# A change to a kernel

A Trainium2 kernel in raw Bass. Each change is traced through the code before it is run; then its result is given, and at the end why.

## The inputs

From the reference program:

~~~python
D_MODEL = 1024
BATCH = 1
SEQ = 256
DEPTH = 2
MEM_LEN = 256
EPS = 1e-6
Q_BLOCK = 128
A_HEADS = 8
A_QK_DIM = 64
A_V_DIM = 2 * A_QK_DIM
A_WIDTH = A_HEADS * A_V_DIM
B_WIDTH = D_MODEL // 2
CONV_W = 3
C_HEADS = 12
C_DIM = 128
C_WIDTH = C_HEADS * C_DIM
X_HEADS = 4
X_DIM = 128
X_WIDTH = X_HEADS * X_DIM
EVEN_MIX = A_WIDTH + B_WIDTH + X_WIDTH
ODD_MIX = C_WIDTH + X_WIDTH
EVEN_IN = 4 * A_WIDTH + 4 * B_WIDTH + 2 * X_WIDTH
ODD_IN = 4 * C_WIDTH + C_HEADS + 2 * X_WIDTH
DEPTH_2 = 1
GRID_W = 64
CTX_LEN = 256
HEAD_DIM = 64
ATTN_HEADS = 8
ATTN_KV_HEADS = 2
GQA_GROUP = ATTN_HEADS // ATTN_KV_HEADS
RET_HEADS = 8
ATTN_WIDTH = ATTN_HEADS * HEAD_DIM
KV_WIDTH = ATTN_KV_HEADS * HEAD_DIM
RET_WIDTH = RET_HEADS * HEAD_DIM
MIX_WIDTH = ATTN_WIDTH + RET_WIDTH
IN_PROJ_WIDTH = ATTN_WIDTH + 2 * KV_WIDTH + 4 * RET_WIDTH
FFN_HIDDEN = -(-8 * D_MODEL // (3 * 256)) * 256
N_MOD = 6
QBLOCK = 128
RET_CHUNK = 128
ROPE_BASE = 10000.0
ATTN_SCALE = HEAD_DIM ** -0.5
def setup_inputs(seed=0):
    out = dict(first_inputs(seed))
    for name, value in second_inputs(seed + 1).items():
        if name != "x":
            out[name + "_2"] = value
    return out
def setup_inputs(seed=0):
    import zlib
    import numpy as np
    out = dict(_drawn_inputs(seed))
    spreads = {}
    factors = {'e_norm_g': 3.112,
     'e_a_q_norm_g': 8.0,
     'e_a_k_norm_g': 8.0,
     'e_a_out_norm_g': 7.789,
     'e_b_conv_b': 8.0,
     'e_x_q_norm_g': 8.0,
     'e_x_k_norm_g': 8.0,
     'e_mem_norm_g': 8.0,
     'o_norm_g': 8.0,
     'o_c_q_norm_g': 8.0,
     'o_c_k_norm_g': 8.0,
     'o_x_q_norm_g': 8.0,
     'o_x_k_norm_g': 8.0,
     'o_mem_norm_g': 8.0,
     'g_post_mix_2': 200.0,
     'g_pre_ffn_2': 86.31,
     'g_post_ffn_2': 190.879,
     'q_norm_g_2': 64.0,
     'k_norm_g_2': 64.0,
     'ctx_2': 3.382,
     'c_ctx_2': 3.86,
     'b_mod_2': 8.0,
     'g_pre_mix_2': 8.0,
     'ret_decay_fwd_2': 8.0,
     'ret_decay_bwd_2': 8.0}
    for name, (base, spread) in spreads.items():
        noise = np.random.default_rng([zlib.crc32(name.encode()), seed]).standard_normal(out[name].shape)
        drawn = base * np.exp(spread * noise) if base else spread * noise
        out[name] = __import__('jax').numpy.asarray(drawn.astype(out[name].dtype))
    for name, factor in factors.items():
        out[name] = (out[name] * factor).astype(out[name].dtype)
    return out
~~~

## The kernel

This version passes the check below. Parts that the changes do not touch are left out, as marked.

~~~python
import math
from contextlib import ExitStack
import numpy as np
import concourse.bass as bass
from concourse import mybir
F32 = mybir.dt.float32
F32R = mybir.dt.float32r
ACT = mybir.ActivationFunctionType
ALU = mybir.AluOpType
AX = mybir.AxisListType
P = 128
D = 1024
T = 256
NT = T // P
KT = D // P
CW = 512
# ... lines 17 to 30 left out
def constants():
# ... lines 32 to 39 left out
    pos = np.arange(T).reshape(NT, P).T.astype(np.float32)
    parts["expo"] = np.concatenate([pos + 1, T - pos, T - 1 - pos, pos], axis=1)
    at, out = 0, []
# ... lines 43 to 46 left out
    first = np.concatenate(out, axis=1)
# ... lines 48 to 57 left out
    return first, ret, np.ascontiguousarray(np.concatenate([cc, ss], axis=1))
# ... lines 59 to 65 left out
        self.kind, self.on, self.free = kind, {}, {}
        self.panel, self.sub, self.h, self.src, self.dst, self.waits = panel, sub, h, src, dst, waits
# ... lines 68 to 70 left out
        self.what, self.after, self.rows, self.chunk, self.u, self.ctx = what, after, rows, chunk, u, ctx
        self.prev, self.mod_read, self.bias_done, self.which, self.mod_sb = prev, mod_read, bias_done, which, mod_sb
        self.v_evac, self.g, self.rope_done, self.qfb, self.prev_o = v_evac, g, rope_done, qfb, prev_o
        self.qkT_sb, self.m_ready, self.am_ready, self.ret_sb = qkT_sb, m_ready, am_ready, ret_sb
        self.gate_ready, self.first, self.sq_ready = gate_ready, first, sq_ready
# ... lines 76 to 78 left out
        self.w, self.col, self.ncols, self.src, self.orient, self.kts = w, col, ncols, src, orient, kts
# ... lines 80 to 82 left out
        self.first, self.last = first, last
        self.pair, self.by_k = None, None
# ... lines 85 to 90 left out
        self.gain, self.rows, self.part, self.base, self.kT_sb = gain, rows, part, base, kT_sb
# ... lines 92 to 94 left out
class Plan:
    def __init__(self):
        self.steps = []
        self.count = {}
# ... lines 99 to 101 left out
        self.src = {}
        self.tile_ready = {}
        self.later = {}
        self.pos = 0
# ... lines 106 to 109 left out
        self.chunks = []
        self.pending = {}
        self.put_off = []
    def tick(self, st, *names):
        for n in names:
            self.count[n] = self.count.get(n, 0) + 1
            st.on[n] = self.count[n]
        if "ms_ready" in names and st.kind != "pv":
            st.ms_before, self.stat_ms = self.stat_ms, st.on["ms_ready"]
    def step(self, kind, **kw):
        st = Step(kind, **kw)
        self.steps.append(st)
        return st
    def uses(self, st, bank, by):
        st.free[bank] = self.busy.get(bank)
        self.busy[bank] = (by, st.on[by])
    def next_acc(self, st, by):
        st.acc = self.acc_uses % 2
# ... lines 128 to 130 left out
    def panel(self, w, col, ncols, src, evac, orient="tok", kts=KT, opened=False, order=None, put_off=False, heads_first=False, **kw):
# ... lines 132 to 156 left out
    def parts(self, pan, first, end):
        subk = PAIRK if pan.orient == "pair" else SUBK
        for k0 in range(first, end, subk):
            nk = min(subk, end - k0)
            first = pan.done == 0
# ... lines 162 to 205 left out
    def at(self, pos, make, rank=0):
        self.later.setdefault(max(pos, self.pos), []).append((rank, len(self.steps), make))
# ... lines 208 to 214 left out
        st = self.step("rows_norm", src=src, dst=dst, waits=waits, both=both, summed=summed)
# ... lines 216 to 223 left out
    def transposed(self, norm, key, scale, bias=None, pos=None, banks=("s0", "s1", "tp", "o")):
# ... lines 225 to 243 left out
        def after(make):
# ... lines 245 to 249 left out
        st = self.step("rows_T0", xn=xn, ready=ready[0])
# ... lines 251 to 269 left out
        a.pair, b.pair = "first", a
# ... lines 271 to 274 left out
        st = self.step("mix_rows", part=t, summed=ends, which=which, mod_sb=mod_sb)
# ... lines 276 to 282 left out
        st = self.step("mix_add", part=rows.part, first=rows)
# ... lines 284 to 286 left out
        st = self.step("row_stat", part=add.part, first=add)
# ... lines 288 to 291 left out
        st = self.step("row_scale", part=stat.part, first=stat)
        self.tick(st, "rows_ready", "rows_act")
        return st
    def head(self, h, pos, gap=4):
# ... lines 296 to 342 left out
        def due(at, make, rank=0):
# ... lines 344 to 352 left out
    def grouped(self, pos, q, lat):
        units = [Unit(n) for n in range(8)]
        def scores(x):
# ... lines 356 to 412 left out
    def residual(self):
        return [(n, self.count[n]) for n in ("resid_done", "post_done") if n in self.count]
    def load(self, what, after=0, rows=0):
        st = self.step("load", what=what, after=after, rows=rows)
        self.tick(st, "loaded_" + what)
        return st
    def mod(self, pos, chunk, ctx=False, gap=2):
        pos = max(pos, self.pos)
# ... lines 421 to 427 stand in the diff
        def out():
# ... lines 429 to 436 stand in the diff
        if chunk in GATE_CHUNKS:
            self.summed[chunk] = done
# ... lines 439 to 444 stand in the diff
            self.tick(st, "gate_ps", "gate_sb")
            self.uses(st, "tp", "gate_sb")
            self.chunks.append(chunk)
        self.at(max(pos, self.pos), rows, 2)
def make_plan(stop=None):
    pl = Plan()
# ... lines 451 to 457 left out
    st = pl.norm_rows("g0", "g0", ("loaded_x0", 16), ("loaded_x1", 16), both=True)
# ... lines 459 to 469 left out
    for chunk in range(4):
# ... lines 471 to 492 left out
    st = pl.step("conv", gate=ev.on["gate_ready"])
    pl.tick(st, "ytmp_ready", "yhi_ready", "y_ready")
    for k in range(8, 12):
        pl.tile_ready[k] = st.on["y_ready"]
# ... lines 497 to 503 left out
    st = pl.norm_rows("h", "gates", both=True, summed=outs)
# ... lines 505 to 507 left out
    pl.tile_ready = {}
    W = "o_w_in"
    pl.panel(W, 6144, 12, "x", "forget", "row")
    def forget_turn():
        st = pl.step("forget_turn")
        pl.tick(st, "forget_ps", "forget_in")
        pl.uses(st, "o", "forget_in")
        pl.step("forget_log")
    pl.at(pl.pos, forget_turn)
    def forget_sum():
        st = pl.step("forget_sum")
# ... lines 519 to 524 stand in the diff
    for chunk in (6, 7, 8, 9, *GATE_CHUNKS[:2]):
        m = pl.mod(m, chunk)
    pl.panel(W, 6668, CW, "x", "gate", "col", tile=12)
# ... lines 528 to 537 stand in the diff
            assert not pl.pending["g2"]
            pl.load("ctx", after=pl.count["o_ps"])
            pl.load("rope", after=pl.count["o_ps"])
# ... lines 541 to 543 left out
        evs.append(pl.panel(W, 3072 + CW * g, CW, "x", "copy", dst=(buf, 2)))
# ... lines 545 to 551 left out
        b = heads("C", buf, evs, b, 4, 4 * g, gap=3 if g == 2 else 4, rows=masked)
        pl.panel(W, 4608 + CW * g, CW, "x", "gate", "col", tile=4 * g)
    assert not pl.pending["g0"]
    pl.load("post_mix", after=pl.count["o_ps"], rows=pl.count["rt_ps"])
    assert m <= pl.pos + 4, (m, pl.pos)
    pl.gate_row(pl.pos + 6, 4)
    pl.gate_row(pl.pos + 9, 5)
    V = "w_in_2"
# ... lines 560 to 569 stand in the diff
    if stop == 2:
        pl.flush()
        pl.step("store")
        return finish(pl)
    pl.load("ret", after=pl.count["o_ps"])
    st = pl.norm_rows("h", "gates", both=True, summed=[o.panel.ev for o in outs])
    pl.step("decays")
    pl.panel(V, 1280, CW, "side", "copy", dst=("g2", 0))
# ... lines 578 to 582 left out
    pl.tile_ready = {}
# ... lines 584 to 586 left out
    def ctx_state():
        st = pl.step("ctx_state", v_evac=v_evac)
# ... lines 589 to 601 left out
    def gqa_kT():
        st = pl.step("gqa_kT", ready=[("rope_done", lat.on["rope_done"])])
# ... lines 604 to 626 left out
    pl.tile_ready = {}
    pl.pair_last()
    rows, add, stat, scaled = {}, {}, {}, {}
    rows[0] = pl.mix_rows(outs, 0, 0, pl.count["gate_sb"])
    add[0] = pl.mix_add(rows[0])
    rows[1] = pl.mix_rows(outs, 1, 0, pl.count["gate_sb"])
# ... lines 633 to 660 left out
def retention(pl, rq, pos):
    ready = [("rope_done", rq[1].on["rope_done"]), ("v_evac", rq[2].on["v_evac"])]
    turned, queries, scores, out = {}, {}, {}, {}
    def ret_q():
        st = pl.step("ret_q", rope_done=pl.count["rope_done"])
# ... lines 666 to 686 left out
        st = pl.step("ret_norm", half=half, ret_sb=pl.count["ret_sb"])
# ... lines 688 to 690 left out
        st = pl.step("ret_out", half=half, gate_ready=pl.gated[4])
# ... lines 692 to 699 left out
        pl.at(pos + n, lambda n=n: beside(n))
        if n % 2 == 0 and n > 0:
            pl.at(pos + n, lambda n=n: ret_norm(n // 2 - 1), 2)
# ... lines 703 to 709 stand in the diff
        if st.kind == "split":
            out.append(st)
            held = [(n - 1, kind, x) for n, kind, x in held]
        rest = []
        for n, kind, x in held:
            needed = st.kind not in PASSABLE and not (st.kind == "rows_norm" and not st.both) \
                or (st.kind in ("PT", "oT") and x.h and x.h is st.h)
# ... lines 717 to 731 left out
        elif st.kind in ("evac_normrope", "conv") or (st.kind == "evac_rope" and not st.panel.put_off) \
# ... lines 733 to 735 left out
def finish(pl):
# ... lines 737 to 744 left out
    for st in pl.steps:
# ... lines 746 to 757 left out
    for st in out:
# ... lines 759 to 767 left out
        elif st.kind == "mod":
            if st.part == 0:
                mod_load = Load(len(raws), "w_mod", st.u * RAWK * P, RAWK, st.chunk * CW, CW, None)
                raws.append(mod_load)
            st.raw = mod_load
            st.raw.read = ("mod_read", st.on["mod_read"])
# ... lines 774 to 780 stand in the diff
forget_sb forget_ps logf_ready logf_e cum_ps cum_sb cum_sb2 cum_out rows_in mask0 mask1
gq_ps gq_sb gs_ps g_max g_exp g_p gPT_ps gPT_sb go_ps
kfb_ready state_ps state_sb kT_ps kT_sb qfb_ready m_arg m_exp m_ready am_ready ret_sb ret_mid rn_ready
post_done t0_done mcol_done cols_ps cols_sb gains_ready lam_in lam_exp tanh_c lg_exp dec_arg dec_exp setup_pool gate_ps gate_sb logf_a
taps_done dve_chain act_chain pool_chain stored""".split()
def program(nc, w, out, stop=None):
    first_c, ret_c, rope_c = constants()
    pl = make_plan(stop)
    ctx = ExitStack()
    with ctx:
        place = [(nc.sbuf_base + 31) // 32 * 32]
        def sb(name, shape, dtype=F32, at=None):
# ... lines 793 to 814 left out
        gates = sb("gates", [P, 16, T])
        h_res = sb("h_res", [P, NT, D])
        pbuf = sb("pbuf", [P, 768])
# ... lines 818 to 823 stand in the diff
        negcum = sb("negcum", [P, 4, T])
# ... lines 825 to 830 stand in the diff
        cst = sb("cst", [P, nfirst])
        rows1, rows2 = macc[:, 0, 0:P], macc[0:9, 0, P:2 * P]
        cols = sb("cols", [P, P + 9])
# ... lines 834 to 837 left out
        modc = sb("modc", [P, 2, 48])
# ... lines 839 to 858 left out
        ident = const("ident")
        ones = const("tri", P, 2 * P)
# ... lines 861 to 867 left out
        kfb = gflat[:, 2048:4096].rearrange("p (t h f d) -> p t h f d", t=NT, h=8, f=2)
# ... lines 869 to 884 left out
        tp = ctx.enter_context(nc.psum_tensor("tp", [P, CW], F32))
        opsum = ctx.enter_context(nc.psum_tensor("opsum", [P, CW], F32))
        S = {n: ctx.enter_context(nc.semaphore(n)) for n in SEMS}
# ... lines 888 to 918 left out
        def _(sp):
            for t in range(NT):
                sp.dma_start(rows_of["g0"][:, t, :], w["x"][0, t * P:(t + 1) * P, :]).then_inc(S[f"loaded_x{t}"], 16)
            for r in pl.raws:
# ... lines 923 to 925 left out
                src = w[r.w][r.row:r.row + r.nk * P, r.col:r.col + r.ncols].rearrange("(k p) n -> p k n", p=P)
# ... lines 927 to 929 left out
            for t in range(NT):
                sp.wait_ge(S[name], pl.count[name] - (t == 0 and name == "post_done"))
# ... lines 932 to 936 left out
        def _(pe):
            mm, tr = nc.tensor.matmul, nc.tensor.transpose
            def wait(pair):
                if pair:
                    pe.wait_ge(S[pair[0]], pair[1])
# ... lines 942 to 961 left out
            def sub(st):
# ... lines 963 to 976 left out
                    tok_tile(s.pair, 1).then_inc(S["sub_done"], 1)
# ... lines 978 to 1002 left out
                last.then_inc(S["sub_done"], 1)
            def setup(st):
                pe.wait_ge(S["loaded_rows"], 16 * 3)
                tr(tp[:, 0:P], rows1, ident)
                mm(tp[:, P:P + 9], rows2, ident[0:9, 0:9], is_transpose=True).then_inc(S["cols_ps"], 1)
            def rows_T(st):
                wait(st.free[st.bank])
                for pair in st.ready:
                    wait(pair)
# ... lines 1012 to 1018 left out
            def rows_T0(st):
                for b in ("s0", "s1", "tp", "o"):
                    wait(st.free[b])
# ... lines 1022 to 1031 left out
            def qkT_(st):
                h = st.h
                wait(st.free["tp"])
                for pair in h.ready:
                    wait(pair)
# ... lines 1037 to 1042 left out
            def scores(st):
                h = st.h
                pe.wait_ge(S["qkT_sb"], st.qkT_sb)
                for b in h.banks:
                    wait(st.free[b])
# ... lines 1048 to 1059 left out
            def PT(st):
                h = st.h
                pe.wait_ge(S["p_ready"], st.p_ready)
                wait(st.free["tp"])
# ... lines 1064 to 1070 left out
            def pv(st):
                h = st.h
                pe.wait_ge(S["PT_sb"], st.PT_sb)
                wait(st.free["o"])
                for pair in h.ready:
                    wait(pair)
# ... lines 1077 to 1085 left out
                else:
                    mm(opsum[:, 0:T], v[:, 0, :], ptb[:, 0:T], start=True, stop=False)
                    last = mm(opsum[:, 0:T], v[:, 1, :], ptb[:, T:2 * T], start=False, stop=True)
                last.then_inc(S["o_ps"], 1)
            def oT(st):
                pe.wait_ge(S["on_ready"], st.on_ready)
                wait(st.free["tp"])
                tr(tp[:, 0:P], ytok[:, 0:P], ident)
                tr(tp[:, P:T], ytok[:, P:T], ident).then_inc(S["oT_ps"], 1)
# ... lines 1095 to 1106 stand in the diff
                mm(tp[:, :], ones, macc[:, st.chunk % 2, :], start=True, stop=True).then_inc(S["gate_ps"], 1)
            def forget_turn(st):
                pe.wait_ge(S["forget_sb"], 1)
                wait(st.free["o"])
                for t in range(NT):
                    last = tr(opsum[:, 12 * t:12 * t + 12], cumT[:, t * P:(t + 1) * P], ident[0:12, 0:12])
                last.then_inc(S["forget_ps"], 1)
            def forget_sum(st):
                pe.wait_ge(S["logf_ready"], st.on["logf_ready"])
                wait(st.free["o"])
# ... lines 1117 to 1123 left out
            def ctx_state(st):
                pe.wait_ge(S["kfb_ready"], 4)
                pe.wait_ge(S["v_evac"], st.v_evac)
                wait(st.free["o"])
# ... lines 1128 to 1133 left out
            def g_q(st):
                for pair in st.ready:
                    wait(pair)
                wait(st.free[("tp", "o")[st.half]])
# ... lines 1138 to 1144 left out
            def g_scores(st):
# ... lines 1146 to 1148 left out
                for b in ("s0", "s1"):
                    wait(st.free[b])
# ... lines 1151 to 1154 left out
            def g_PT(st):
                x = st.h
                pe.wait_ge(S["g_p"], x.norm.on[("g_p0", "g_p")[st.part]])
                wait(st.free["tp"])
# ... lines 1159 to 1161 left out
            def g_pv(st):
                x = st.h
                pe.wait_ge(S["gPT_sb"], st.PT_sb)
                wait(st.free.get("o"))
                for pair in st.ready:
                    wait(pair)
# ... lines 1168 to 1173 left out
            def gqa_kT(st):
                for pair in st.ready:
                    wait(pair)
                wait(st.free["tp"])
# ... lines 1178 to 1180 left out
            def ret_T(st):
                wait(st.free["tp"])
                for pair in st.ready:
                    wait(pair)
                for i in (0, 1):
                    src = grp("g1", i).rearrange("p (t n) -> p t n", t=NT)
# ... lines 1187 to 1189 left out
            def ret_T2(st):
                wait(st.free["tp"])
# ... lines 1192 to 1196 left out
            def ret_scores(st):
                pe.wait_ge(S["qkT_sb"], st.qkT_sb)
                wait(st.free["s0"])
                wait(st.free["s1"])
# ... lines 1201 to 1205 left out
            def ret_pv(st):
                pe.wait_ge(S["am_ready"], st.am_ready)
                pe.wait_ge(S["qkT_sb"], st.qkT_sb)
                wait(st.free["o"])
# ... lines 1210 to 1218 left out
            def ret_out(st):
                pe.wait_ge(S["rn_ready"], st.on["rn_ready"])
                wait(st.free["tp"])
                for k in range(2):
                    for t in range(NT):
                        kk = 2 * st.half + k
# ... lines 1225 to 1231 stand in the diff
            for st in pl.steps:
                if st.kind in does:
                    does[st.kind](st)
        @block.scalar
        def _(act):
# ... lines 1237 to 1239 left out
            act.dma_start(macc[:, 0, 0:P], w["vec_rows"][0:P, :]).then_inc(S["loaded_rows"], 16)
            act.dma_start(cst[:, 0:n_id], w["const_first"][:, 0:n_id]).then_inc(S["loaded_rows"], 16)
            act.dma_start(macc[0:9, 0, P:2 * P], w["vec_rows"][P:P + 9, :]).then_inc(S["loaded_rows"], 16)
# ... lines 1243 to 1245 left out
            def wait(pair):
                if pair and pair[1] > 0:
                    act.wait_ge(S[pair[0]], pair[1])
            def link(ins):
                chain[0] += 1
                ins.then_inc(S["act_chain"], 1)
                act.wait_ge(S["act_chain"], chain[0])
# ... lines 1253 to 1256 left out
            def before_squares(st):
                wait(("ms_ready", st.ms_before))
                wait(st.free["scr"])
# ... lines 1260 to 1265 left out
            def split(st):
                s = st.sub
                raw_wait(act, s.raw)
                if s.i >= SPLIT_SLOTS:
                    act.wait_ge(S["sub_done"], s.i - SPLIT_SLOTS + 1)
                n = s.panel.ncols
                nc.scalar.copy(slab(whi, s.i % SPLIT_SLOTS, 0, s.nk, n),
                               slab(raw, s.raw.i % RAW_SLOTS, s.koff, s.nk, n)).then_inc(S["hi_ready"], 1)
# ... lines 1274 to 1289 left out
            def rows_T(st):
# ... lines 1291 to 1299 left out
                wait(("mcol_done", st.ready_cols))
                b = scale_cols(st.bias)
                tmp = scr[:, st.q % 2 * CW:st.q % 2 * CW + CW].rearrange("p (k t) -> p k t", t=T)
                for dst in (hi, tmp):
                    if dst is tmp:
                        wait(st.free["scr"] if st.q == 0 else ("rt_lo", st.on["rt_lo"] - 2))
# ... lines 1306 to 1310 left out
            def rows_Tk(st):
# ... lines 1312 to 1316 left out
                wait(("mcol_done", st.ready_cols))
                f(hi, x, ACT.Identity, scale=a, bias=b)
                if k == 0:
                    wait(st.free["scr"])
# ... lines 1321 to 1323 left out
            def mix_rows(st):
                for i, x in enumerate(st.summed):
                    if st.part == 0:
                        wait(("t0_done", x.on["t0_done"]))
                        wait(st.free["scr"])
                    else:
                        act.wait_ge(S["sub_done"], x.done)
# ... lines 1331 to 1333 left out
            def row_stat(st):
                wait(("post_done", st.first.on["post_done"]))
                wait(st.free["scr"])
                f(scr[:, :], h_res[:, st.part, :], ACT.Square, accum_out=stat(st, 0)[:, 0:1]).then_inc(S["sq_ready"], 1)
            def row_scale(st):
                wait(("rstd_ready", st.first.on["rstd_ready"]))
                f(rows_of["gates"][:, st.part, CW:D], h_res[:, st.part, CW:D], ACT.Copy, scale=stat(st.first, 2)[:, 0:1])\
                    .then_inc(S["rows_act"], 1)
            def evac_resid(st):
                wait(st.free["scr"])
# ... lines 1344 to 1371 left out
            def conv(st):
# ... lines 1373 to 1379 left out
            def forget_sum(st):
                wait(("cum_sb", 1))
                nc.scalar.mul(cumT, opsum[0:12, 64:64 + T], -1.0).then_inc(S["cum_sb2"], 1)
            def qkT_(st):
# ... lines 1384 to 1388 left out
                f(qkT[:, 1, :], tp[:, T:2 * T], ACT.Copy).then_inc(S["qkT_sb"], 1)
# ... lines 1390 to 1405 left out
            def PT(st):
# ... lines 1407 to 1409 left out
                nc.scalar.copy(ptb[:, 0:n], tp[:, 0:n]).then_inc(S["PT_sb"], 1)
            def pv(st):
# ... lines 1412 to 1419 left out
                else:
                    wait(("ytmp_ready", st.on["ytmp_ready"]))
                    nc.scalar.copy(yhi[:, h.tile, :], ytmp[:, :]).then_inc(S["yhi_ready"], 1)
            def oT(st):
                wait(("ytmp_ready", st.on["ytmp_ready"]))
                nc.scalar.copy(yhi[:, st.h.tile, :], ytmp[:, :]).then_inc(S["yhi_ready"], 1)
# ... lines 1426 to 1431 left out
            def ctx_state(st):
                wait(("state_ps", 1))
                nc.scalar.mul(sfb, opsum[:, :].rearrange("p (h d) -> p h d", h=8), 0.125).then_inc(S["state_sb"], 1)
            def evac_kv(st):
                act.wait_ge(S["sub_done"], st.done)
# ... lines 1437 to 1442 left out
            def g_q(st):
# ... lines 1444 to 1447 left out
            def g_exps(st):
                x = st.h
                wait(("g_max", x.scores.on["g_max"]))
# ... lines 1451 to 1455 left out
            def g_PT(st):
# ... lines 1457 to 1460 left out
            def g_pv(st):
                if st.h.t == 1:
                    wait(("go_ps", st.on["go_ps"]))
                    nc.scalar.copy(yhi[:, st.h.j, :], opsum[:, 0:T]).then_inc(S["yhi_ready"], 1)
            def gqa_kT(st):
                wait(("kT_ps", 1))
                nc.scalar.copy(kT2[:, :], tp[:, :]).then_inc(S["kT_sb"], 1)
            def ret_T(st):
# ... lines 1469 to 1471 left out
                f(qkT[:, 1, :], tp[:, T:2 * T], ACT.Copy).then_inc(S["qkT_sb"], 1)
            def ret_T2(st):
                wait(("qkT_ps", st.on["qkT_ps"]))
                wait(("o_ps", st.prev_o))
                nc.scalar.copy(qfbT, tp[:, :].rearrange("p (a t) -> p a t", t=T)).then_inc(S["qkT_sb"], 1)
            def ret_exp(st):
# ... lines 1478 to 1489 left out
            def ret_out(st):
                wait(("ytmp_ready", st.on["ytmp_ready"]))
                k = 4 + 2 * st.half
                nc.scalar.copy(yhi[:, k:k + 2, :], scr[:, 0:512].rearrange("p (k t) -> p k t", t=T))\
                    .then_inc(S["yhi_ready"], 1)
# ... lines 1495 to 1503 stand in the diff
                f(scr[:, 0:CW], acc2(st.acc)[:, 0, :], ACT.Square, accum_out=mixsq[:, st.c, 0:1])\
                    .then_inc(S["sq_ready"], 1)
# ... lines 1506 to 1512 left out
            def evac_ff(st):
                act.wait_ge(S["sub_done"], st.done)
                if st.kind == "evac_ffa":
                    wait(("gate_ready", st.on["gate_ready"] - 1))
                else:
                    wait(st.free["scr"])
                nc.scalar.copy(half_of(st), acc2(st.acc)[:, :, T:2 * T]).then_inc(S["ff_lo"], 1)
# ... lines 1520 to 1524 left out
            def late_two(st):
                st = st.first
                if st.kind == "evac_ffb":
                    wait(("ytmp_ready", st.on["ytmp_ready"]))
                    nc.scalar.copy(y_part(st.tiles[0], 2, 0), half_of(st)).then_inc(S["yhi_ready"], 1)
            does = {"setup_gains": setup_gains, "split": split, "rows_norm": rows_norm, "rows_T": rows_T, "rows_Tk": rows_Tk,
# ... lines 1531 to 1542 left out
        def _(dve):
            tt, ts, stt = nc.vector.tensor_tensor, nc.vector.tensor_scalar, nc.vector.scalar_tensor_tensor
            chain = [0]
            def wait(pair):
                if pair and pair[1] > 0:
                    dve.wait_ge(S[pair[0]], pair[1])
            def link(ins):
                chain[0] += 1
                ins.then_inc(S["dve_chain"], 1)
                dve.wait_ge(S["dve_chain"], chain[0])
# ... lines 1553 to 1584 left out
            def split(st):
                s, n = st.sub, st.sub.panel.ncols
                dve.wait_ge(S["hi_ready"], s.i + 1)
                slot = s.i % SPLIT_SLOTS
                tt(slab(wlo, slot, 0, s.nk, n), slab(raw, s.raw.i % RAW_SLOTS, s.koff, s.nk, n),
                   slab(whi, slot, 0, s.nk, n).bitcast(F32), ALU.subtract).then_inc(S["lo_ready"], 1)
# ... lines 1591 to 1597 left out
            def rows_norm(st):
# ... lines 1599 to 1606 left out
                dst, src = rows_of[st.dst], rows_of[st.src]
                for c in (slice(0, CW), slice(CW, D)):
                    ts(dst[:, 0, c], src[:, 0, c], stat(st, 2)[:, 0:1], None, ALU.mult).then_inc(S["rows_ready"], 1)
            def rows_norm_late(st):
                wait(("rstd_ready", st.on["rstd_ready"]))
                dst, src = rows_of[st.dst], rows_of[st.src]
# ... lines 1613 to 1649 left out
            def conv_taps(st):
# ... lines 1651 to 1663 left out
            def conv_mul(st):
# ... lines 1665 to 1668 left out
            def conv(st):
# ... lines 1670 to 1684 left out
            def evac_forget(st):
                dve.wait_ge(S["sub_done"], st.done)
                nc.vector.tensor_copy(cumT, acc[0:12, 2 * st.acc, 0:T]).then_inc(S["forget_sb"], 1)
            def forget_turn(st):
# ... lines 1689 to 1695 left out
            def forget_sum(st):
# ... lines 1697 to 1701 left out
            def scores(st):
# ... lines 1703 to 1716 left out
                if h.type == "C":
                    wait(("PT_ps", st.prev_pt))
                    wait(("mask1", h.rows["mask1"]))
# ... lines 1720 to 1751 left out
            def pv(st):
# ... lines 1753 to 1763 left out
            def g_scores(st):
# ... lines 1765 to 1767 left out
            def g_norm(st):
# ... lines 1769 to 1774 left out
            def g_pv(st):
# ... lines 1776 to 1785 left out
            def oT(st):
# ... lines 1787 to 1792 left out
            def mod(st):
                raw_wait(dve, st.raw)
                wait(("mod_read", st.prev))
# ... lines 1796 to 1801 stand in the diff
                    m = macc[:, v if st.ctx else st.chunk % 2, :]
                    if k == 0:
                        ins = ts(m, src, c, None, ALU.mult)
                    else:
                        ins = stt(m, src, c, m, ALU.mult, ALU.add)
                ins.then_inc(S["mod_read"], 1)
            def gate_rows(st):
                c, i = st.chunk, st.chunk >= 6
                at = slice((c % 2) * CW, (c % 2 + 1) * CW)
                dve.wait_ge(S["loaded_post_ffn" if i else "loaded_post_mix"], 16 * 2)
                wait(("gate_ps", st.on["gate_ps"]))
                g, b = post_gain[i][:, at], gate_bias[i][:, at]
# ... lines 1814 to 1822 stand in the diff
                    last = stt(mcol[name][:, :], modc[:, v, at:at + 8], 1.0, cols[:, ROW[g]:ROW[g] + 8],
                               ALU.add, ALU.mult)
                last.then_inc(S["mcol_done"], 1)
                wait(("mcol_done", st.on["mcol_done"]))
            def rope_tables(st):
# ... lines 1828 to 1859 left out
            def evac_rope(st):
                dve.wait_ge(S["sub_done"], st.done)
                wait(st.free["scr"])
# ... lines 1863 to 1906 left out
            def kfb_(st):
                wait(("dec_exp", 1))
                wait(("v_evac", st.v_evac))
                decayed(kfb, grp("g2", 0), 2, st.q // 2, st.q % 2).then_inc(S["kfb_ready"], 1)
# ... lines 1911 to 1916 left out
            def ret_arg(st):
                h = st.h
                dve.wait_ge(S["loaded_ret"], 16)
                wait(("lg_exp", 1))
                dve.wait_ge(S["sub_done"], st.after)
# ... lines 1922 to 1927 left out
            def ret_two(st):
                wait(("m_exp", st.h + 1))
                stt(ret_d[:, st.h, :], ident, 1.0, ret_d[:, st.h, :], ALU.add, ALU.mult).then_inc(S["m_ready"], 1)
# ... lines 1931 to 1960 left out
            def evac_mix(st):
                dve.wait_ge(S["sub_done"], st.done)
                wait(("gate_sb", st.mod_sb))
                c = slice(st.c * CW, (st.c + 1) * CW)
                tt(mixed[:, 1, c], acc2(st.acc)[:, 1, :], post_gain[st.which][:, c], ALU.mult).then_inc(S["v_evac"], 1)
                wait(("sq_ready", st.on["sq_ready"] - 1))
                tt(mixed[:, 0, c], acc2(st.acc)[:, 0, :], post_gain[st.which][:, c], ALU.mult).then_inc(S["v_evac"], 1)
            def mix_rows(st):
                t, n = st.part, len(st.summed)
                wait(("gate_sb", st.mod_sb))
                for i, x in enumerate(st.summed):
# ... lines 1972 to 1978 left out
                    tt(mixed[:, t, c], acc2(x.acc)[:, t, :], post_gain[st.which][:, c], ALU.mult).then_inc(S["v_evac"], 1)
# ... lines 1980 to 1988 left out
            def row_scale(st):
                wait(("rstd_ready", st.first.on["rstd_ready"]))
# ... lines 1991 to 2023 left out
            does = {"setup": setup, "setup_gains": setup_gains, "split": split, "rows_norm": rows_norm,
# ... lines 2025 to 2038 left out
        def _(pool):
            def wait(pair):
                if pair and pair[1] > 0:
                    pool.wait_ge(S[pair[0]], pair[1])
            groups_of = {"rows_norm": NT, "evac_norm": 16, "evac_normrope": 16, "evac_ctxkv": 4, "evac_latkv": 4,
                         "pv": NT, "ret_norm": 8, "mix_rows": 1, "row_stat": 1}
            def rstd(st):
                n = 1024 // st.gs if st.kind == "evac_norm" else groups_of[st.kind]
                i = 3 * (st.on["rstd_ready"] % 3)
                ms, to = (pv_stat[:, i, :] for i in (1, 2)) if st.kind == "pv" else (small[:, i + k, 0:n] for k in (1, 2))
                wait(("ms_ready", st.on["ms_ready"]))
                nc.gpsimd.tensor_tensor(to, ms, half_neg[:, 0:n], ALU.pow).then_inc(S["rstd_ready"], 1)
            def forget_sum(st):
                wait(("cum_sb2", 1))
                pool.dma_start(scratch, cumT).then_inc(S["cum_out"], 16)
# ... lines 2054 to 2059 stand in the diff
                for dst, src, name in ((negcum0[:, :, :], negcum[:, :, 0:P], "mask0"),
# ... lines 2061 to 2066 stand in the diff
                    .then_inc(S["loaded_h"], 16)
            def load(st):
                wait(("o_ps", st.after))
                wait(("rt_ps", st.rows))
# ... lines 2071 to 2081 left out
                else:
                    i = st.what == "post_ffn"
                    pool.dma_start(post_gain[i], w["g_post_ffn_2" if i else "g_post_mix_2"].to_broadcast([P, D]))\
                        .then_inc(s, 16)
                    row = ROW["b_mod"] + (40 if i else 16)
                    pool.dma_start(gate_bias[i].rearrange("p (r n) -> p r n", n=P),
# ... lines 2088 to 2094 stand in the diff
                if st.kind in groups_of and "rstd_ready" in st.on:
                    rstd(st)
_INS = ["x", "mem", "e_norm_g", "e_w_in", "e_w_out", "e_a_q_norm_g", "e_a_k_norm_g", "e_a_lambda",
# ... lines 2098 to 2128 left out
    named.update(const_first=first_c, const_ret=ret_c, const_rope=rope_c)
# ... lines 2130 to 2138 left out
~~~

## The check

Each version is built for the chip and then run in the instruction-level simulator with its race detector on. The run must end, and the outputs must be finite and agree with the reference within bounds. A version can fail by a data race, a semaphore race, a deadlock, NaN or inf, wrong values, a read of memory that it has not written, or a refusal by the build. The simulator fills memory that was never written with NaN and refuses most reads of bytes that still belong to an earlier tile.

## Change 1, to the kernel above

~~~diff
--- before.py
+++ after.py
@@ -421,7 +421,7 @@
         stride = 2 if ctx else 1
         def read(k):
             st = self.step("mod", chunk=chunk, u=k // RAWK, part=k % RAWK, ctx=ctx, prev=self.count.get("mod_read", 0),
-                           after=self.count.get("mod_ps", 0))
+                           after=self.count.get("mod_ps", 0), rows=self.count.get(f"mod_row{chunk % 2}", 0))
             self.tick(st, "mod_read")
             done.append(st.on["mod_read"])
         done = []
@@ -429,8 +429,13 @@
             st = self.step("mod_out", chunk=chunk, ctx=ctx, mod_read=done[-1])
             self.tick(st, "mod_ps", "mod_sb")
             self.uses(st, "tp", "mod_sb")
+            st.rows = self.count.get(f"mod_row{1 - chunk % 2}", 0)
+            self.at(self.pos + 1, lambda: self.step("mod_take", first=st), -2)
+            self.at(self.pos + 2, lambda: rows(st))
+        def rows(out):
+            st = self.step("mod_row", first=out)
+            self.tick(st, *(f"mod_row{chunk % 2}",) * 2)
             self.chunks.append(chunk)
-            self.at(self.pos + 1, lambda: self.step("mod_take", first=st), -2)
         last = pos + (KT - 1) * stride
         for k in range(KT):
             self.at(pos + k * stride, lambda k=k: read(k), 3)
@@ -439,6 +444,14 @@
         else:
             self.at(last + gap, out, 2)
         return last + (max(4, gap + 1) if ctx else 1)
+    def mod_turn(self, pos, which, chunks):
+        def turn():
+            assert set(chunks) <= set(self.chunks)
+            st = self.step("mod_turn", which=which, rows=[(f"mod_row{i}", 16 * self.count[f"mod_row{i}"]) for i in range(2)])
+            self.tick(st, "turn_ps", "mcol_done")
+            self.uses(st, "tp", "mcol_done")
+            self.at(self.pos + 1, lambda: self.step("mod_cols", which=which, first=st), -2)
+        self.at(max(pos, self.pos), turn, 2)
     def gate_row(self, pos, chunk):
         def rows():
             st = self.step("gate_rows", chunk=chunk, mod_read=self.summed[chunk][KT - 1])
@@ -519,6 +532,7 @@
         pl.tick(st, "logf_ready", "cum_ps", "cum_sb", "cum_sb2", "cum_out")
         pl.uses(st, "o", "cum_sb2")
     pl.at(pl.pos + 2, forget_sum)
+    pl.mod_turn(pl.pos + 3, "mix", range(4))
     evs.append(pl.panel(W, 6156, CW, "x", "norm", gs=128, dst=("g1", 0)))
     b = heads("X", "g1", evs, pl.pos, 4, 12, gain="ox")
     m = max(m, pl.pos + 4)
@@ -528,10 +542,6 @@
     def context():
         st = pl.norm_rows("g2", "g2", ("loaded_ctx", 16))
         pl.transposed(st, "side", "ctx_A", "ctx_B", pos=[pl.pos + n for n in (3, 4, 6, 7)], banks=("s0", "o", "s0", "s1"))
-    def mix_cols():
-        assert set(range(4)) <= set(pl.chunks)
-        pl.tick(pl.step("mod_cols", which="mix", mod_sb=pl.count["mod_sb"]), "mcol_done")
-    pl.at(pl.pos + 1, mix_cols, 3)
     for g in range(3):
         buf = ("g2", "g0", "g1")[g]
         if g == 2:
@@ -560,10 +570,7 @@
     pl.panel(V, 512, 256, "side", "ctxkv")
     outs = [pl.panel("o_w_out", c * CW, CW, "y", "resid", kts=ODD_Y // P, c=c, opened=True) for c in range(2)]
     pl.at(pl.pos + 9, lambda: pl.step("rope_tables"))
-    def ffn_cols():
-        assert set(range(4, 10)) <= set(pl.chunks)
-        pl.tick(pl.step("mod_cols", which="ffn", mod_sb=pl.count["mod_sb"]), "mcol_done")
-    pl.at(pl.pos + 11, ffn_cols)
+    pl.mod_turn(pl.pos + 11, "ffn", range(6, 10))
     for c, a, e in ((0, 12, 16), (0, 0, 8), (1, 12, 16), (0, 8, 12), (1, 0, 12)):
         pl.parts(outs[c].panel, a, e)
     assert not any(pl.pending.values())
@@ -703,7 +710,7 @@
     pl.at(pos + 4, lambda: ret_out(0), 3)
     return lambda: ret_out(1)
 PASSABLE = ("sub", "split", "rows_T", "evac_norm", "evac_copy", "evac_gate", "evac_conv_h", "evac_conv_c", "evac_conv_b",
-            "evac_conv_z", "qkT", "scores", "PT", "pv", "oT", "forget_rows", "mod", "mod_out", "mod_take", "gate_rows", "load", "g_q", "gqa_kT", "g_scores", "g_exps", "g_norm", "g_PT", "g_pv", "ret_arg", "ret_exp", "ret_two", "kfb", "forget_turn", "rope_tables", "mod_cols", "conv_taps", "conv_mul", "conv", "evac_ffa", "evac_ffb")
+            "evac_conv_z", "qkT", "scores", "PT", "pv", "oT", "forget_rows", "mod", "mod_out", "mod_take", "mod_row", "mod_turn", "gate_rows", "load", "g_q", "gqa_kT", "g_scores", "g_exps", "g_norm", "g_PT", "g_pv", "ret_arg", "ret_exp", "ret_two", "kfb", "forget_turn", "rope_tables", "mod_cols", "conv_taps", "conv_mul", "conv", "evac_ffa", "evac_ffb")
 def late_halves(steps):
     out, held = [], []
     for st in steps:
@@ -774,7 +781,7 @@
     pl.steps, pl.raws = out, raws
     return pl
 SEMS = """raw_loaded0 raw_loaded1 raw_loaded2 raw_loaded3 raw_loaded4 raw_loaded5 loaded_rows loaded_first loaded_x0 loaded_x1 loaded_h loaded_x loaded_ctx loaded_rope
-loaded_ret loaded_post_mix loaded_post_ffn hi_ready lo_ready sub_done mod_read mod_ps mod_sb
+loaded_ret loaded_post_mix loaded_post_ffn hi_ready lo_ready sub_done mod_read mod_ps mod_sb mod_row0 mod_row1 turn_ps
 sq_ready ms_ready rstd_ready rows_ready rows_act rt_ps rt_hi rt_lo qk_evac v_evac tanh_ready gate_ready
 conv_u ff_lo ff_sum resid_done forget_in rope_done norm_mid ytmp_ready yhi_ready y_ready
 qkT_ps qkT_sb s_ps s_rd mx_ready exp_ready p_ready PT_ps PT_sb o_ps on_ready oT_ps
@@ -818,6 +825,7 @@
         ptb = sb("ptb", [P, 512])
         qkT = sb("qkT", [P, 2, T])
         ytmp = sb("ytmp", [P, T])
+        ffn_row = pbuf[0:16, 512:640]
         scr = sb("scr", [P, 1024])
         macc = sb("macc", [P, 2, CW])
         nc_at = place[0]
@@ -825,6 +833,7 @@
         negcum0 = sb("negcum0", [P, 4, P])
         rett = sb("rett", [P, 4, P], at=nc_at)
         ret_d = sb("ret_d", [P, 8, P], at=nc_at + 4 * P * 4)
+        mix_row, mix_st = negcum[0:32, 2, 0:P], negcum0[:, :, :].rearrange("p a n -> p (a n)")
         ytok = sb("ytok", [P, T], at=nc_at)
         pv_sq = sb("pv_sq", [P, T], at=nc_at + T * 4)
         nfirst = first_c.shape[1]
@@ -1095,12 +1104,17 @@
             def mod_out(st):
                 pe.wait_ge(S["mod_read"], st.mod_read)
                 wait(st.free["tp"])
-                for v in range(2 if st.ctx else 1):
-                    src = macc[:, v if st.ctx else st.chunk % 2, :]
-                    for i in range(4):
-                        last = mm(tp[:, v * 4 + i:v * 4 + i + 1], src[:, i * P:(i + 1) * P], ones[:, 0:1],
-                                  start=True, stop=True)
+                for i in range(2):
+                    src = macc[:, i, :] if st.ctx else macc[:, st.chunk % 2, i * T:(i + 1) * T]
+                    last = mm(tp[i * 64:i * 64 + 64, 0:CW if st.ctx else T], ones[:, 0:64], src, start=True, stop=True)
                 last.then_inc(S["mod_ps"], 1)
+            def mod_turn(st):
+                for pair in st.rows:
+                    wait(pair)
+                wait(st.free["tp"])
+                rows = mix_row if st.which == "mix" else ffn_row
+                n = rows.shape[0]
+                tr(tp[:, 0:n], rows, ident[0:n, 0:n]).then_inc(S["turn_ps"], 1)
             def gate_rows(st):
                 pe.wait_ge(S["mod_read"], st.mod_read)
                 wait(st.free["tp"])
@@ -1225,7 +1239,7 @@
                         last = tr(tp[:, k * T + t * P:k * T + (t + 1) * P], ret[:, t, kk * P:(kk + 1) * P], ident)
                 last.then_inc(S["rt_ps"], 1)
             does = {"sub": sub, "setup": setup, "rows_T": rows_T, "rows_T0": rows_T0, "rows_T1": rows_T1, "qkT": qkT_, "scores": scores, "PT": PT, "pv": pv,
-                    "oT": oT, "mod_out": mod_out, "gate_rows": gate_rows, "forget_turn": forget_turn, "forget_sum": forget_sum, "ctx_state": ctx_state,
+                    "oT": oT, "mod_out": mod_out, "mod_turn": mod_turn, "gate_rows": gate_rows, "forget_turn": forget_turn, "forget_sum": forget_sum, "ctx_state": ctx_state,
                     "gqa_kT": gqa_kT, "g_q": g_q, "g_scores": g_scores, "g_PT": g_PT, "g_pv": g_pv,
                     "ret_T": ret_T, "ret_T2": ret_T2, "ret_scores": ret_scores, "ret_pv": ret_pv,
                     "ret_out": ret_out}
@@ -1495,9 +1509,11 @@
             def mod_take(st):
                 st = st.first
                 wait(("mod_ps", st.on["mod_ps"]))
-                n = 2 if st.ctx else 1
-                nc.scalar.copy(modc[:, 0:n, 4 * st.chunk:4 * st.chunk + 4],
-                               tp[:, 0:4 * n].rearrange("p (v i) -> p v i", v=n)).then_inc(S["mod_sb"], 1)
+                if st.ctx:
+                    wait((f"mod_row{1 - st.chunk % 2}", 16 * st.rows))
+                    nc.scalar.copy(mix_st, tp[:, :]).then_inc(S["mod_sb"], 1)
+                else:
+                    nc.scalar.copy(macc[:, st.chunk % 2, 0:T], tp[:, 0:T]).then_inc(S["mod_sb"], 1)
             def evac_mix(st):
                 act.wait_ge(S["sub_done"], st.done)
                 wait(st.free["scr"])
@@ -1796,6 +1812,7 @@
                 k = RAWK * st.u + st.part
                 if k == 0:
                     wait(("mod_ps", st.after))
+                    wait((f"mod_row{st.chunk % 2}", 16 * st.rows))
                 src = raw[:, st.raw.i % RAW_SLOTS, st.part, :]
                 for v in range(2 if st.ctx else 1):
                     c = scol[:, 8 * v + k:8 * v + k + 1]
@@ -1814,9 +1831,10 @@
                 link(tt(b, tp[:, :], b, ALU.add))
                 tt(g, b, g, ALU.mult).then_inc(S["gate_sb"], 1)
             def mod_cols(st):
-                wait(("mod_sb", st.mod_sb))
                 n, a, b = (2, 0, 16) if st.which == "mix" else (1, 24, 40)
-                link(tt(modc[:, 0:n, a:b], modc[:, 0:n, a:b],
+                st = st.first
+                wait(("turn_ps", st.on["turn_ps"]))
+                link(tt(modc[:, 0:n, a:b], tp[:, 0:16 * n].rearrange("p (v i) -> p v i", v=n),
                         cols[:, ROW["b_mod"] + a:ROW["b_mod"] + b].unsqueeze(1).to_broadcast([P, n, b - a]), ALU.add))
                 for name, v, at, g in ((("mix_A", 0, 8, "pre_mix"), ("ctx_A", 1, 8, "pre_mix"))
                                        if st.which == "mix" else (("ffn_A", 0, 32, "pre_ffn"),)):
@@ -2054,6 +2072,7 @@
             def forget_rows(st):
                 wait(("s_rd", st.prev))
                 wait(("cum_out", 16))
+                wait(("mcol_done", 1))
                 pool.dma_start(negcum[:, :, :], scratch[4 * st.g:4 * st.g + 4, :].unsqueeze(0).to_broadcast([P, 4, T]))\
                     .then_inc(S["rows_in"], 16)
                 wait(("rows_in", 16 * st.on["rows_in"]))
@@ -2061,6 +2080,16 @@
                                        (negcum[:, :, P:T], negcum[:, :, P:T], "mask1")):
                     nc.gpsimd.affine_select(out=dst, in_=src, pattern=[[0, 4], [-1, P]], compare_op=ALU.is_ge,
                                             fill=BIG, base=0, channel_multiplier=1).then_inc(S[name], 1)
+            def mod_row(st):
+                st = st.first
+                wait(("mod_sb", st.on["mod_sb"]))
+                for i in range(2):
+                    if st.ctx:
+                        src, r, dst = mix_st[64 * i:64 * i + 1, :], 16 * i + 4 * st.chunk, mix_row
+                    else:
+                        src, r, dst = macc[64 * i:64 * i + 1, st.chunk % 2, 0:T], 4 * (st.chunk - 6) + 2 * i, ffn_row
+                    n = src.shape[1] // P
+                    pool.dma_start(dst[r:r + n, :], src.rearrange("o (i n) -> o i n", n=P)).then_inc(S[f"mod_row{st.chunk % 2}"], 16)
             def load_mem(st):
                 pool.wait_ge(S["raw_loaded1"], 16)
                 pool.dma_start(h_res[:, :, :], w["mem"].rearrange("b (t p) d -> p (b t) d", p=P))\
@@ -2088,7 +2117,7 @@
                                    w["vec_rows"][row:row + 8, :].unsqueeze(0).to_broadcast([P, 8, P])).then_inc(s, 16)
             nc.gpsimd.memset(half_neg[:, :], -0.5).then_inc(S["setup_pool"], 1)
             pool.wait_ge(S["setup_pool"], 1)
-            does = {"load_mem": load_mem, "forget_sum": forget_sum, "forget_rows": forget_rows, "load": load}
+            does = {"load_mem": load_mem, "mod_row": mod_row, "forget_sum": forget_sum, "forget_rows": forget_rows, "load": load}
             for st in pl.steps:
                 if st.kind in does:
                     does[st.kind](st)
~~~

### Trace

1. Hunks in order.
 - `mod.read`: each step gets `rows`, the count of `mod_row{chunk % 2}`.
 - `mod.out`: `st.rows` holds the other parity's count; `mod_take` stays at +1; a new `mod_row` at +2 ticks its semaphore twice and appends the chunk.
 - `mod_turn`: new step; bank tp, semaphores `turn_ps` and `mcol_done`, `mod_cols` at +1.
 - `mix_cols` and `ffn_cols` are replaced by `mod_turn` calls; PASSABLE and SEMS gain names.
 - Buffers: `ffn_row = pbuf[0:16, 512:640]`, `mix_row = negcum[0:32, 2, 0:P]`, `mix_st` = `negcum0` flattened to 512 columns.
 - PE: `mod_out` becomes two matmuls with 64 stationary columns; `mod_turn` transposes.
 - ACT `mod_take` copies tp to `mix_st` or `macc`. DVE `mod` gains a wait; `mod_cols` reads tp.
 - Pool: `forget_rows` waits `mcol_done` 1; `mod_row` issues two DMAs.

2. Plan names. `def rows(out)` receives the step as its parameter, and `lambda: rows(st)` closes over the local `st` of `out()`, so nothing is misnamed. `Step` already carries `rows`, `first`, `which`. `mod_cols` reads `st.which` before and after `st = st.first`; both steps were given `which`. `st.on["mcol_done"]` is ticked on the `mod_turn` step, which is what `st` then names. This closes.

3. Matmul shapes. Context chunk: `ones[:, 0:64]` against `macc[:, i, :]`, output `tp[i*64:i*64+64, 0:512]`, 2048 bytes, one bank. Plain chunk: 256 columns, halves 0:256 and 256:512. Both have `start=True`: does the second clear the first's result? The Trainium skill's PSUM page states that the first flag clears bits over the written quadrants only, and clears no data. Partitions 0–63 and 64–127 are different quadrants, and nothing accumulates. Output start 64 with 64 columns fits the array. Every one of the 64 output rows equals the column sum, so row 0 and row 64 carry the values needed.

4. Index map. Context chunk 0: `mix_st[0]` goes to `mix_row[0:4]`, `mix_st[64]` to 16:20. Chunk 3: 12:16 and 28:32. All 32 rows are written. Transposed, `tp[:, 0:32]` viewed as v=2, i=16 lands in `modc[:, 0:2, 0:16]`, four columns per chunk as before. Plain chunk 6: rows 0:2 and 2:4; chunk 9: 12:14 and 14:16. All 16 rows are written, and they land in `modc[:, 0:1, 24:40]`, which is chunks 6 to 9. Chunks 4 and 5 go to 16:24, which `mod_cols` never used. The indices agree.

5. `mix_st` reuse. Could chunk 1's ACT copy overwrite it while chunk 0's DMA still reads? Chunk 1 waits `mod_row0` at 16 * 2 = 32, both DMAs of chunk 0. Chunk 2 waits `mod_row1` at 32, chunk 3 waits `mod_row0` at 64. Chunk 0 has count 0, which ACT's `wait` skips. With 8 reads at stride 2 and `out` after them, the earlier `mod_row` step is counted by then. Ordered.

6. `macc` reuse. A plain `mod_take` writes `macc[:, c % 2, 0:256]` after `mod_ps`, hence after PE has read it. Chunk 8 begins at least 8 positions after chunk 7 began; chunk 6's row step lies at last+4 and chunk 8's first read at last+9. So chunk 8's `rows` includes chunk 6: parity 0 counts chunks 0, 2, 6, giving 6, a wait at 96. A gate chunk of parity 0 then waits at 128, including chunk 8. Chunk 7 uses the other half. Each overwrite follows its DMA.

7. Semaphore counting. Can chunk 6's increments satisfy a wait meant for chunk 2? Chunk 6's DVE `k == 0` already waits `mod_row0` at 64, so its DMA cannot be issued until chunks 0 and 2 are done; likewise chunk 2 waits 32. The two DMAs of one step share a semaphore but are only waited on as a total of 32, the full count that the DMA page requires. The `mod_turn` waits are 64 on each parity for mix and 128 for ffn. Unambiguous.

8. Banks. `mod_turn` waits the previous holder of tp and registers `mcol_done`. `mod_cols` waits `turn_ps`, reads tp in a linked `tt`, then increments `mcol_done` on its last instruction. The next tp user therefore waits past the read. The `tt` has one PSUM and one SBUF input, writing fp32 SBUF: legal. The removed `mod_sb` wait protected `modc` from ACT, which no longer writes it.

9. Overlap of `mix_row`. With `negcum` at `nc_at`, as the neighbouring lines suggest (its address line is not the changed one), index 2 is bytes 2048–2559; `ytok` covers 0–1023 and `pv_sq` 1024–2047. `negcum0` lies past both. `rett` and `ret_d` cover the same bytes but belong to a later phase. `forget_rows` overwrites `negcum` and `negcum0` only after `mcol_done` 1, by which time the transpose and all eight staging DMAs are done. The only printed tick of `mcol_done` before it is the mix turn.

10. Deadlock. Pool reaches `forget_rows` and waits for the mix turn; that turn needs the `mod_row` steps of chunks 0–3, which the assert places earlier in the plan. `forget_rows` also needs `cum_out`, ticked at +2, and the turn is at +3. Nothing printed before the turn depends on the masks. Whether the assert holds at the earlier position depends on the left-out panel lengths; no printed line contradicts it.

11. DMA operands. The source is viewed `[1, 4, 128]` (or `[1, 2, 128]`), the destination is `[4, 128]` (or `[2, 128]`). Element counts match, and the source steps only within one partition; the destination steps partitions in dim 0. Neither breaks the DMA page's dim-0 rule. Whether the builder wants equal ranks is not stated by the Trainium skill; the leading 1 remains a small risk.

12. `ffn_row`. Does a head write `pbuf[:, 512:640]` between chunk 6's DMA and the ffn turn? The lines using `pbuf` are left out. `ptb` holds 512 columns and `PT` copies `0:n` into it; a head that writes only `pbuf[:, 0:512]` does not touch `ffn_row`. Later DVE writers follow `turn_ps` through `mod_cols`. No printed line shows a collision.

13. Weighing. No certain fault was found. The riskiest accesses are `ffn_row` in `pbuf`, resting on unseen users, and the DMA view ranks. The riskiest visible one, the in-place `macc` staging, is closed by `wait((f"mod_row{st.chunk % 2}", 16 * st.rows))`, and the `negcum` staging by `wait(("mcol_done", 1))`. The forecast is a pass; if it fails, a collision in `pbuf` is likeliest.

Verdict before the run: it passes the check (chance of passing: 72 in 100).

### Result

The version passed the check. It also gave the right result on a Trainium2 chip.

## Why change 1 passed

A near version failed with a semaphore race:

~~~text
SemaphoreRace: Pool (I-11145) increments semaphore 123:mod_row from 192 to 208 and is not ordered after DVE (I-9887)'s wait for it >= 192, which can be met by Pool (I-11140) (incremented it to 176), Pool (I-11141) (incremented it to 192) and also by Pool (I-11141) (incremented it to 192) and this update: on hardware the wait may pass after either.
~~~

From that version to this one (the hunks that bear on the fault; 2 others are left out):

~~~diff
--- before.py
+++ after.py
@@ -422,5 +422,5 @@
         def read(k):
             st = self.step("mod", chunk=chunk, u=k // RAWK, part=k % RAWK, ctx=ctx, prev=self.count.get("mod_read", 0),
-                           after=self.count.get("mod_ps", 0), rows=self.count.get("mod_row", 0))
+                           after=self.count.get("mod_ps", 0), rows=self.count.get(f"mod_row{chunk % 2}", 0))
             self.tick(st, "mod_read")
             done.append(st.on["mod_read"])
@@ -430,10 +430,10 @@
             self.tick(st, "mod_ps", "mod_sb")
             self.uses(st, "tp", "mod_sb")
-            st.rows = self.count.get("mod_row", 0)
+            st.rows = self.count.get(f"mod_row{1 - chunk % 2}", 0)
             self.at(self.pos + 1, lambda: self.step("mod_take", first=st), -2)
             self.at(self.pos + 2, lambda: rows(st))
         def rows(out):
             st = self.step("mod_row", first=out)
-            self.tick(st, "mod_row", "mod_row")
+            self.tick(st, *(f"mod_row{chunk % 2}",) * 2)
             self.chunks.append(chunk)
         last = pos + (KT - 1) * stride
@@ -782,5 +782,5 @@
     return pl
 SEMS = """raw_loaded0 raw_loaded1 raw_loaded2 raw_loaded3 raw_loaded4 raw_loaded5 loaded_rows loaded_first loaded_x0 loaded_x1 loaded_h loaded_x loaded_ctx loaded_rope
-loaded_ret loaded_post_mix loaded_post_ffn hi_ready lo_ready sub_done mod_read mod_ps mod_sb mod_row turn_ps
+loaded_ret loaded_post_mix loaded_post_ffn hi_ready lo_ready sub_done mod_read mod_ps mod_sb mod_row0 mod_row1 turn_ps
 sq_ready ms_ready rstd_ready rows_ready rows_act rt_ps rt_hi rt_lo qk_evac v_evac tanh_ready gate_ready
 conv_u ff_lo ff_sum resid_done forget_in rope_done norm_mid ytmp_ready yhi_ready y_ready
@@ -1510,5 +1511,5 @@
                 wait(("mod_ps", st.on["mod_ps"]))
                 if st.ctx:
-                    wait(("mod_row", 16 * st.rows))
+                    wait((f"mod_row{1 - st.chunk % 2}", 16 * st.rows))
                     nc.scalar.copy(mix_st, tp[:, :]).then_inc(S["mod_sb"], 1)
                 else:
@@ -1812,5 +1813,5 @@
                 if k == 0:
                     wait(("mod_ps", st.after))
-                    wait(("mod_row", 16 * st.rows))
+                    wait((f"mod_row{st.chunk % 2}", 16 * st.rows))
                 src = raw[:, st.raw.i % RAW_SLOTS, st.part, :]
                 for v in range(2 if st.ctx else 1):
@@ -2089,5 +2090,5 @@
                         src, r, dst = macc[64 * i:64 * i + 1, st.chunk % 2, 0:T], 4 * (st.chunk - 6) + 2 * i, ffn_row
                     n = src.shape[1] // P
-                    pool.dma_start(dst[r:r + n, :], src.rearrange("o (i n) -> o i n", n=P)).then_inc(S["mod_row"], 16)
+                    pool.dma_start(dst[r:r + n, :], src.rearrange("o (i n) -> o i n", n=P)).then_inc(S[f"mod_row{st.chunk % 2}"], 16)
             def load_mem(st):
                 pool.wait_ge(S["raw_loaded1"], 16)
~~~

The change stages modulation rows by DMA through two places: `macc`, whose halves alternate by chunk parity for the plain chunks, and `mix_st`, which every context chunk reuses. A writer must not overwrite either while an earlier row DMA still reads it. The easiest place to break was the count that proves this.

DVE's reuse of `macc[:, chunk % 2, :]` needs only the earlier DMAs of the same parity; a chunk of the other parity may meanwhile issue its own. In the near version both parities increment one `mod_row`. The message shows the result: DVE's wait for 192 can be met by I-11140 and I-11141, or also by I-11141 and I-11145's update from 192 to 208, which nothing orders after the wait or after the increments it counts. DMA engines finish independently, so a total of 192 need not mean that the earlier DMAs have landed.

Here `then_inc(S[f"mod_row{st.chunk % 2}"], 16)` splits the count, and `wait((f"mod_row{st.chunk % 2}", 16 * st.rows))` reads the half's own parity. The next DMAs on that semaphore are issued only after DVE has passed its wait and refilled `macc`; for a plain chunk they read that same half. `mix_st` is guarded by `mod_row{1 - st.chunk % 2}`, the preceding context chunk's count. The rule comes from the message; the DMA page gives the same hazard for two DMAs sharing a semaphore.

The trace in hindsight. The forecast was right. Steps 5 to 7 decided it: the waits on each parity and the full 32 per chunk. Step 7 argues from the refill order, without stating that a shared semaphore would fail.

Step 4 is false in "Chunks 4 and 5 go to 16:24, which `mod_cols` never used": `gate_row` takes those chunks from `self.summed`, which only a chunk in `GATE_CHUNKS` fills, so neither `mod_take` nor `mod_row` runs for them and nothing is put in 16:24. That `mod_cols` never used those columns is true. The old `ffn_cols` assert covered 4 to 9, while the columns used were 24:40.

Steps 9, 10 and 12 rested on left-out lines: other ticks of `mcol_done`, panel lengths and the users of `pbuf`. The layout that step 9 hedges is printed: `nc_at = place[0]` stands directly before the line that allocates `negcum`. The pass settles for this schedule the doubts on DMA view ranks, the assert and `ffn_row`.

To carry over. When DMAs that read alternating buffers are counted by semaphore, check that every DMA that raises the semaphore and that a wait does not count is ordered after the wait or after the increments the wait counts; here one count per buffer parity did that where a shared count raced.
